# A change to a kernel

A Trainium2 kernel in Tile for eight cores. Each change is traced through the code before it is run; then its result is given, and at the end why.

## The inputs

From the reference program:

~~~python
D_MODEL = 1024
BATCH = 1
SEQ = 1024
DEPTH = 1
CHUNK = 64
Q_BLOCK = 128
HEAD_DIM = 64
DA_HEADS = 4
DA_VDIM = 2 * HEAD_DIM
DA_QK_WIDTH = DA_HEADS * 2 * HEAD_DIM
DA_WIDTH = DA_HEADS * DA_VDIM
SB_HEADS = 8
SB_WIDTH = SB_HEADS * HEAD_DIM
MIX_WIDTH = DA_WIDTH + SB_WIDTH
IN_WIDTH = 2 * DA_QK_WIDTH + DA_WIDTH + 3 * SB_WIDTH
ROPE_THETA = 500000.0
ROPE_DIM = HEAD_DIM // 4
PEER_HEADS = 8
PEER_QDIM = 256
PEER_HALF = PEER_QDIM // 2
N_KEYS = 128
N_EXPERTS = N_KEYS * N_KEYS
PEER_TOPK = 16
PEER_TOKEN_BLOCK = 128
EPS = 1e-6
kernel_name = "hybrid_diffattn_stickbreaking_peer"
_drawn_inputs = setup_float32
def setup_float32(seed: int = 0) -> dict:
    key = jax.random.key(0)
    ks = jax.random.split(key, 12)
    f32 = jnp.float32
    nrm = lambda k, shp, sc: jax.random.normal(k, shp, f32) * sc
    return {
        "x": nrm(ks[0], (BATCH, SEQ, D_MODEL), 1.0),
        "norm1_g": 1.0 + nrm(ks[1], (DEPTH, D_MODEL), 0.02),
        "w_in": nrm(ks[2], (DEPTH, D_MODEL, IN_WIDTH), D_MODEL ** -0.5),
        "da_qk_norm_g": 1.0 + nrm(ks[3], (DEPTH, 2, HEAD_DIM), 0.02),
        "da_lambda": nrm(ks[4], (DEPTH, 4, HEAD_DIM), 0.1),
        "da_subln_g": 1.0 + nrm(ks[5], (DEPTH, DA_VDIM), 0.02),
        "w_out": nrm(ks[6], (DEPTH, MIX_WIDTH, D_MODEL), MIX_WIDTH ** -0.5),
        "norm2_g": 1.0 + nrm(ks[7], (DEPTH, D_MODEL), 0.02),
        "peer_wq": nrm(ks[8], (DEPTH, D_MODEL, PEER_HEADS * PEER_QDIM), D_MODEL ** -0.5),
        "peer_keys": nrm(ks[9], (DEPTH, PEER_HEADS, 2, N_KEYS, PEER_HALF), PEER_HALF ** -0.5),
        "peer_u": nrm(ks[10], (DEPTH, N_EXPERTS, D_MODEL), D_MODEL ** -0.5),
        "peer_v": nrm(ks[11], (DEPTH, N_EXPERTS, D_MODEL), PEER_HEADS ** -0.5),
    }
def setup_float32(seed=0):
    import zlib
    import numpy as np
    out = dict(_drawn_inputs(seed))
    spreads = {}
    factors = {'da_lambda': 126.824, 'da_subln_g': 2.898, 'norm2_g': 4.259}
    for name, (base, spread) in spreads.items():
        noise = np.random.default_rng([zlib.crc32(name.encode()), seed]).standard_normal(out[name].shape)
        drawn = base * np.exp(spread * noise) if base else spread * noise
        out[name] = __import__('jax').numpy.asarray(drawn.astype(out[name].dtype))
    for name, factor in factors.items():
        out[name] = (out[name] * factor).astype(out[name].dtype)
    return out
def setup_inputs():
    return {k: jnp.asarray(v).astype(jnp.bfloat16) for k, v in setup_float32(0).items()}
~~~

## The kernel

This version passes the check below.

~~~python
import math
from contextlib import ExitStack
import ml_dtypes
import numpy as np
from concourse import bass, mybir
from concourse.kernels.custom_comms.mesh import (
    tile_mesh_allgather_device,
    tile_mesh_alltoall_device,
    tile_mesh_reducescatter_device,
)
BF = mybir.dt.bfloat16
F32 = mybir.dt.float32
U32 = mybir.dt.uint32
I32 = mybir.dt.int32
AF = mybir.ActivationFunctionType
OP = mybir.AluOpType
AX = mybir.AxisListType
GROUPS = [list(range(8))]
EPS = 1e-6
NEG = -1e30
def input_shard_spec():
    ax = ("core_a", "core_b", "hbm")
    return {
        "peer_u": (None, ax, None),
        "peer_v": (None, ax, None),
    }
def _consts():
    p = np.arange(128)
    parts = {}
    parts["ident"] = np.eye(128)
    blk = p // 64
    parts["bones"] = (blk[:, None] == blk[None, :]) / 64.0
    rot = np.zeros((128, 128))
    for base in (0, 64):
        for d in range(8):
            rot[base + d + 8, base + d] = -1.0
            rot[base + d, base + d + 8] = 1.0
    parts["rot"] = rot
    parts["msb"] = np.where(p[:, None] >= p[None, :], NEG, 0.0)
    parts["mdq"] = np.where(blk[None, :] > blk[:, None], NEG, 0.0)
    parts["mdk"] = np.where(blk[:, None] > blk[None, :], NEG, 0.0)
    parts["negtri"] = -(p[:, None] >= p[None, :]).astype(np.float32)
    parts["negones"] = -np.ones((128, 128))
    sl, cur = {}, 0
    for k, v in parts.items():
        sl[k] = (cur, cur + v.shape[1])
        cur += v.shape[1]
    data = np.concatenate([v.astype(np.float32) for v in parts.values()], axis=1).astype(ml_dtypes.bfloat16)
    pos = np.arange(1024, dtype=np.float32)
    inv = (1.0 / (500000.0 ** (np.arange(0, 16, 2, dtype=np.float32) / 16))).astype(np.float32)
    ang = pos[None, :] * inv[:, None]
    cs = np.zeros((16, 2, 1024), np.float32)
    for half in (0, 8):
        cs[half : half + 8, 0] = np.cos(ang)
        cs[half : half + 8, 1] = np.sin(ang)
    off = [0, 16, 32, 40] + [48 + 4 * i for i in range(12)]
    rows = np.repeat(p, 16)
    return data, sl, cs, rows.astype(np.float32).astype(ml_dtypes.bfloat16), off
def kernel(tc, ins, outs):
    nc = tc.nc
    out = outs[0]
    x = ins["x"][0]
    w_in = ins["w_in"][0]
    pu = ins["peer_u"][0]
    pv = ins["peer_v"][0]
    cdata, csl, csdata, rowdata, offs = _consts()
    cdram = nc.inline_tensor(cdata, name="kconsts")
    csdram = nc.inline_tensor(csdata, name="krope")
    rowdram = nc.inline_tensor(rowdata, name="krows")
    hdram = nc.dram_tensor("hres_scratch", [128, 1024], F32)
    ncc = cdata.shape[1]
    sy, sc, ve, te, gp = nc.sync, nc.scalar, nc.vector, nc.tensor, nc.gpsimd
    pid = nc.sync.partition_id()
    with ExitStack() as st:
        pers = st.enter_context(tc.sbuf_pool(name="pers", bufs=1))
        cst = pers.tile([128, ncc], BF, name="cst")
        def C(name, lo=0, hi=None):
            a, b = csl[name]
            return cst[:, a + lo : (b if hi is None else a + hi)]
        uT = pers.tile([128, 8, 2048], BF, name="uT")
        wq = pers.tile([128, 8, 2048], BF, name="wq", tag="wqv")
        keysT = pers.tile([128, 1, 2048], BF, name="keysT")
        xn2T = pers.tile([128, 8, 128], BF, name="xn2T")
        hres = pers.tile([128, 1024], F32, name="hres")
        small = pers.tile([128, 64], F32, name="small")
        irep = pers.tile([128, 128, 16], BF, name="irep")
        epsb = pers.tile([128, 1], F32, name="epsb")
        ve.memset(epsb[:], EPS)
        sc.preload_act_table_set("natural_log_exp_and_others")
        with tc.sbuf_pool(name="att", bufs=1) as att, tc.sbuf_pool(name="att2", bufs=2) as att2, tc.psum_pool(name="psa", bufs=2) as psp:
            def ps2(dt=F32, n=1024):
                return psp.tile([128, n], dt, name="ps", tag="ps")
            def ps1(dt=F32, n=512):
                return psp.tile([128, n], dt, name="po", tag="po", bufs=4)
            def pst():
                return psp.tile([128, 512], BF, name="pt", tag="ps")
            g1 = att.tile([128, 8], BF, name="g1")
            gqk = att.tile([128, 1], BF, name="gqk")
            wS = att.tile([128, 8, 448], BF, name="wS")
            xT = att.tile([128, 8, 1024], BF, name="xT", tag="xa")
            lpt = att.tile([128, 256], BF, name="lpt")
            subg = att.tile([128, 128], BF, name="subg")
            g2row = att.tile([128, 1024], BF, name="g2row")
            onesd = att.tile([128, 128], BF, name="onesd")
            wrm = att.tile([128, 512], BF, name="wrm")
            csT = att.tile([128, 2, 1024], F32, name="csT", tag="t_cs")
            xown = att.tile([128, 1024], BF, name="xown")
            wo = att.tile([128, 8, 1024], BF, name="wo")
            a2r = att.tile([128, 8, 192], BF, name="a2r")
            ve.memset(onesd[:], 1.0 / 1024)
            ve.memset(wrm[:], 0.0)
            gp.memset(csT[:, 0, :], 1.0)
            gp.memset(csT[:, 1, :], 0.0)
            cols = [
                (128, 64, 1536 + pid * 64),
                (192, 64, 2048 + pid * 64),
                (0, 64, pid * 64),
                (64, 64, 512 + pid * 64),
                (256, 64, 2560 + pid * 64),
                (320, 128, 1024 + (pid // 2) * 128),
            ]
            with nc.allow_non_contiguous_dma(reason="tiny vectors"):
                sc.dma_start(out=g1[:], in_=ins["norm1_g"][0].rearrange("(c p) -> p c", p=128))
                sc.dma_start(out=gqk[:], in_=ins["da_qk_norm_g"][0].rearrange("a d -> (a d)").unsqueeze(1))
            def load_w(o, n, s):
                sy.dma_start(
                    out=wS[:, :, o : o + n],
                    in_=w_in[:, bass.ds(s, n)].rearrange("(c p) n -> p c n", p=128),
                )
            for o, n, s in cols[:4]:
                load_w(o, n, s)
            for t in range(0, 1024, 512):
                sy.dma_start_transpose(out=xT[:, :, t : t + 512], in_=x[t : t + 512, :])
            sy.dma_start(out=cst[:], in_=cdram[:, :])
            for o, n, s in cols[4:]:
                load_w(o, n, s)
            for o in (0, 64):
                sy.dma_start(out=csT[o : o + 16], in_=csdram[:, :, :])
            sy.dma_start(out=lpt[:], in_=ins["da_lambda"][0].rearrange("a d -> (a d)").partition_broadcast(128))
            sy.dma_start(out=subg[:], in_=ins["da_subln_g"][0].partition_broadcast(128))
            sy.dma_start(out=g2row[:], in_=ins["norm2_g"][0].partition_broadcast(128))
            sy.dma_start_transpose(out=keysT[:], in_=ins["peer_keys"][0].rearrange("h c n d -> (h c n) d"))
            for eb in range(4):
                sy.dma_start_transpose(out=uT[:, :, eb * 512 : eb * 512 + 512], in_=pu[eb * 512 : eb * 512 + 512, :])
            sy.dma_start(out=wo[:], in_=ins["w_out"][0].rearrange("(c p) n -> p c n", p=128))
            sy.dma_start(out=xown[:], in_=x[bass.ds(pid * 128, 128), :])
            wqv = ins["peer_wq"][0].rearrange("(c p) n -> p c n", p=128)
            for grp in range(2):
                sy.dma_start(out=wq[:, :, grp * 1024 : grp * 1024 + 1024], in_=wqv[:, :, grp * 1024 : grp * 1024 + 1024])
            sy.dma_start(out=irep[:].rearrange("p a b -> p (a b)"), in_=rowdram[:].partition_broadcast(128))
            def warm(n):
                pw = ps1()
                for k in range(n):
                    ins_ = te.matmul(pw[:], lhsT=wrm[:, 0:128], rhs=wrm[:], start=True, stop=True)
                    tc.keep_in_program_order(ins_)
            warm(30)
            def fold(eng, lo, hi):
                for c in range(8):
                    eng.tensor_scalar(out=wS[:, c, lo:hi], in0=wS[:, c, lo:hi], scalar1=g1[:, c : c + 1], scalar2=None, op0=OP.mult)
            def chunks(lo):
                r = []
                while lo < 1024:
                    hi = min(1024, (lo // 512 + 1) * 512)
                    r.append((lo, hi))
                    lo = hi
                return r
            def mm(o, l, r, start, stop):
                te.matmul(o, lhsT=l, rhs=r, start=start, stop=stop, skip_group_check=True)
            rbc = att.tile([128, 1024], F32, name="rbc", tag="t_rbc")
            rT = att.tile([128, 8], F32, name="rT")
            qkb = att.tile([128, 2, 1024], BF, name="qkb", tag="t_x")
            qa = att.tile([128, 1024], BF, name="qa")
            ka = att.tile([128, 1024], BF, name="ka")
            gqf = att.tile([128, 1], F32, name="gqf")
            rotg = att.tile([128, 128], BF, name="rotg")
            vAB = att.tile([128, 8, 196], BF, name="vAB")
            a2s = att.tile([128, 8, 192], BF, name="a2s")
            racc = att.tile([128, 1024], BF, name="racc", tag="t_racc")
            nmb = att.tile([128, 8], BF, name="nmb")
            rz = att.tile([128, 8], F32, name="rz")
            toff = [sum(1024 - 128 * bb for bb in range(b)) for b in range(8)]
            tri_n = toff[7] + 128
            def tv(t, b, lo, hi):
                return t[:, toff[b] + lo - b * 128 : toff[b] + hi - b * 128]
            spT = att.tile([128, tri_n], BF, name="spT")
            aT = att.tile([128, tri_n], BF, name="aT")
            qb, kb = qkb[:, 0, :], qkb[:, 1, :]
            gp.memset(qkb[0:64], 0.0)
            gp.memset(qa[64:128, :], 0.0)
            gp.memset(ka[64:128, :], 0.0)
            gp.memset(ka[64:65, :], 1.0)
            gp.memset(vAB[:, :, 192:193], 1.0)
            half = [slice(0, 512), slice(512, 1024)]
            def squares(hf):
                sq = []
                for c2 in range(4):
                    q = att2.tile([128, 2, 512], BF, name=f"sq{c2 % 2}")
                    xs = xT[:, 2 * c2 : 2 * c2 + 2, half[hf]]
                    if c2 % 2 == 0:
                        ve.tensor_mul(out=q[:], in0=xs, in1=xs)
                    else:
                        sc.activation(q[:], xs, AF.Square)
                    sq.append(q)
                return sq
            def stats(hf, sq):
                pss = ps1()
                for k in range(2):
                    ve.tensor_add(out=sq[2 * k][:], in0=sq[2 * k][:], in1=sq[2 * k + 1][:])
                    for c in range(2):
                        te.matmul(pss[:], lhsT=onesd[:], rhs=sq[2 * k][:, c, :], start=k == 0 and c == 0, stop=k == 1 and c == 1)
                return pss
            def stats_out(hf, pss):
                lnr = att2.tile([128, 512], F32, name="lnr")
                sc.activation(lnr[:], pss[:], AF.Ln, bias=epsb[:])
                sc.activation(rbc[:, half[hf]], lnr[:], AF.Exp, scale=-0.5)
            def project(hf, o, pa):
                for c in range(8):
                    te.matmul(pa[:, o * 512 : o * 512 + 512], lhsT=wS[:, c, o * 128 : o * 128 + 128], rhs=xT[:, c, half[hf]], start=c == 0, stop=c == 7)
            def scale_rows(hf, pa):
                ts = half[hf]
                qkr = att2.tile([128, 512], F32, name="qkr")
                ve.tensor_mul(out=qkr[:], in0=pa[:, 0:512], in1=rbc[:, ts])
                qnb = att2.tile([128, 512], BF, name="qnb", tag="sqn")
                sc.copy(qnb[:], qkr[:])
                sqq = att2.tile([128, 512], BF, name="sqq", tag="sqn")
                sc.activation(sqq[:], qkr[:], AF.Square)
                t1 = att2.tile([128, 512], F32, name="t1")
                sc.activation(t1[:], qkr[:], AF.Copy, scale=gqf[:])
                gp.tensor_mul(out=t1[:], in0=t1[:], in1=csT[:, 0, ts])
                return qnb, sqq, t1
            def sb_rows(hf, pa):
                ts = half[hf]
                ve.scalar_tensor_tensor(out=qkb[64:128, 0, ts], in0=pa[0:64, 512:1024], scalar=0.125, in1=rbc[0:64, ts], op0=OP.mult, op1=OP.mult)
                ve.tensor_mul(out=qkb[64:128, 1, ts], in0=pa[64:128, 512:1024], in1=rbc[64:128, ts])
            def head_mm(qnb, sqq):
                pr, pq = ps1(), ps1()
                te.matmul(pr[:], lhsT=rotg[:], rhs=qnb[:], start=True, stop=True)
                te.matmul(pq[:], lhsT=C("bones"), rhs=sqq[:], start=True, stop=True)
                return pr, pq
            def head_rn(pq):
                rn = att2.tile([128, 512], F32, name="rn", tag="lnr")
                sc.activation(rn[:], pq[:], AF.Ln, bias=epsb[:])
                sc.activation(rn[:], rn[:], AF.Exp, scale=-0.5)
                return rn
            def rope(hf, pr, t1):
                t2 = att2.tile([128, 512], F32, name="t2", bufs=1)
                ve.tensor_mul(out=t2[:], in0=pr[:], in1=csT[:, 1, half[hf]])
                ve.tensor_add(out=t1[:], in0=t1[:], in1=t2[:])
            def qk_out(hf, t1, rn):
                ve.tensor_mul(out=qa[0:64, half[hf]], in0=t1[0:64], in1=rn[0:64])
                ve.tensor_mul(out=ka[0:64, half[hf]], in0=t1[64:128], in1=rn[64:128])
            def token_rms(hf):
                dg = att2.tile([128, 4, 128], F32, name="dg", tag="qkr")
                gp.tensor_mul(out=dg[:], in0=rbc[:, half[hf]].rearrange("p (b f) -> p b f", b=4), in1=C("ident").unsqueeze(1).to_broadcast([128, 4, 128]))
                ve.reduce_sum(out=rT[:, hf * 4 : hf * 4 + 4], in_=dg[:], axis=AX.X)
            units = [(6, 7), (4, 5), (3,), (2,), (1,), (0,)]
            def span(u):
                if u == (6, 7):
                    return ps1(), {6: -768, 7: -640}, 0
                if u == (4, 5):
                    return ps2(), {4: -512, 5: -128}, 0
                return ps2(), {u[0]: 0}, u[0] * 128
            def unit_out(t, u, p, p0):
                n = sum(1024 - b * 128 for b in u)
                return t[:, toff[u[0]] : toff[u[0]] + n], p[:, p0 : p0 + n]
            def softplus(u):
                pz, z0, p0 = span(u)
                for b in u:
                    for lo, hi in chunks(b * 128):
                        dg = lo == b * 128
                        o = z0[b]
                        mm(pz[:, lo + o : hi + o], kb[:, b * 128 : b * 128 + 128], qb[:, lo:hi], True, not dg)
                        if dg:
                            mm(pz[:, lo + o : lo + o + 128], C("ident"), C("msb"), False, True)
                dst, src = unit_out(spT, u, pz, p0)
                tc.keep_in_program_order(sc.activation(dst, src, AF.Softplus))
            def rowmax(i):
                pS = ps2() if i >= 4 else ps1()
                kend = i * 128 + 128
                for lo, hi in ((0, min(512, kend)), (512, kend)):
                    if hi <= lo:
                        continue
                    dg = lo <= i * 128 < hi
                    mm(pS[:, lo:hi], qa[:, i * 128 : i * 128 + 128], ka[:, lo:hi], True, not dg)
                    if dg:
                        mm(pS[:, i * 128 : kend], C("ident"), C("mdq"), False, True)
                ve.tensor_reduce(out=nmb[:, i : i + 1], in_=pS[:, 0:kend], axis=AX.X, op=OP.max, negate=True)
            def maxrow(hf):
                pm = ps1()
                for i in range(4):
                    mm(pm[64:65, i * 128 : i * 128 + 128], nmb[:, hf * 4 + i : hf * 4 + i + 1], C("ident"), True, True)
                ve.tensor_copy(qa[64:65, half[hf]], pm[64:65, :])
            def values(b):
                pv_ = ps1()
                for c in range(8):
                    te.matmul(pv_[:, 0:192], lhsT=xT[:, c, b * 128 : b * 128 + 128], rhs=wS[:, c, 256:448], start=c == 0, stop=c == 7)
                sc.activation(vAB[:, b, 0:192], pv_[:, 0:192], AF.Copy, scale=rT[:, b : b + 1])
            def sb_weights(u):
                pz, z0, p0 = span(u)
                for b in reversed(u):
                    if b < 7:
                        lo = (b + 1) * 128
                        if b == 6:
                            ve.tensor_copy(racc[:, lo:], tv(spT, 7, lo, 1024))
                        else:
                            ve.tensor_copy(racc[:, lo : lo + 128], tv(spT, b + 1, lo, lo + 128))
                            ve.tensor_add(out=racc[:, lo + 128 :], in0=racc[:, lo + 128 :], in1=tv(spT, b + 1, lo + 128, 1024))
                    o = z0[b]
                    for lo, hi in chunks(b * 128):
                        dg = lo == b * 128
                        mm(pz[:, lo + o : hi + o], kb[:, b * 128 : b * 128 + 128], qb[:, lo:hi], True, False)
                        if dg:
                            mm(pz[:, lo + o : lo + o + 128], C("ident"), C("msb"), False, False)
                        rl = max(lo, (b + 1) * 128)
                        mm(pz[:, lo + o : hi + o], C("negtri"), tv(spT, b, lo, hi), False, rl >= hi)
                        if rl < hi:
                            mm(pz[:, rl + o : hi + o], C("negones"), racc[:, rl:hi], False, True)
                dst, src = unit_out(aT, u, pz, p0)
                sc.activation(dst, src, AF.Exp)
            def da_exp(u):
                pS, z0, p0 = span(u)
                for b in u:
                    o = z0[b]
                    for lo, hi in chunks(b * 128):
                        dg = lo == b * 128
                        mm(pS[:, lo + o : hi + o], ka[:, b * 128 : b * 128 + 128], qa[:, lo:hi], True, not dg)
                        if dg:
                            mm(pS[:, lo + o : lo + o + 128], C("ident"), C("mdk"), False, True)
                dst, src = unit_out(pT, u, pS, p0)
                sc.activation(dst, src, AF.Exp, scale=0.125)
            MS = mybir.EngineType
            with tc.manual_schedule(engines={MS.Activation, MS.DVE, MS.Pool, MS.PE}):
                fold(ve, 0, 256)
                ve.tensor_copy(gqf[:], gqk[:])
                pa0 = ps2()
                project(0, 0, pa0)
                pss = stats(0, squares(0))
                stats_out(0, pss)
                project(0, 1, pa0)
                pa1 = ps2()
                project(1, 0, pa1)
                sq = squares(1)
                ve.tensor_scalar(out=rotg[:], in0=C("rot"), scalar1=gqf[:], scalar2=None, op0=OP.mult)
                qnb, sqq, t10 = scale_rows(0, pa0)
                pr0, pq0 = head_mm(qnb, sqq)
                pss = stats(1, sq)
                stats_out(1, pss)
                project(1, 1, pa1)
                rn0 = head_rn(pq0)
                sb_rows(0, pa0)
                rope(0, pr0, t10)
                fold(ve, 256, 448)
                qnb, sqq, t11 = scale_rows(1, pa1)
                sb_rows(1, pa1)
                pr1, pq1 = head_mm(qnb, sqq)
                rn1 = head_rn(pq1)
            with tc.manual_schedule(engines={MS.Activation, MS.DVE, MS.Pool}):
                qk_out(0, t10, rn0)
                rope(1, pr1, t11)
                qk_out(1, t11, rn1)
                for u in units:
                    softplus(u)
                sc.preload_act_table_set("natural_log_exp_and_others")
                for i in range(4):
                    rowmax(i)
                maxrow(0)
                token_rms(0)
                token_rms(1)
                sb_weights(units[0])
                values(0)
                rowmax(4)
                values(1)
                sb_weights(units[1])
                rowmax(5)
                values(2)
                values(3)
                rowmax(6)
                sb_weights(units[2])
                values(4)
                rowmax(7)
                maxrow(1)
                for k in range(3):
                    sb_weights(units[3 + k])
                    values(5 + k)
                lpr = att.tile([128, 128], F32, name="lpr")
                lv = lpt[:].rearrange("p (a b d) -> p a b d", a=2, b=2)
                ve.tensor_mul(out=lpr[:].rearrange("p (a d) -> p a d", a=2), in0=lv[:, :, 0, :], in1=lv[:, :, 1, :])
                ls = small[:, 0:2]
                ve.reduce_sum(out=ls, in_=lpr[:].rearrange("p (a d) -> p a d", a=2), axis=AX.X)
                le = small[:, 2:4]
                sc.activation(le, ls, AF.Exp)
                neglam = small[:, 4:5]
                ve.tensor_tensor(out=neglam, in0=le[:, 1:2], in1=le[:, 0:1], op=OP.subtract)
                ve.tensor_scalar(out=neglam, in0=neglam, scalar1=-0.2, scalar2=None, op0=OP.add)
                ve.tensor_scalar(out=subg[:], in0=subg[:], scalar1=0.8, scalar2=None, op0=OP.mult)
                pT = att.tile([128, tri_n], BF, name="pT", tag="xa")
                for u in reversed(units):
                    da_exp(u)
                po = psp.tile([128, 8, 64], F32, name="pv", tag="po", bufs=4)
                for i in range(8):
                    for b in range(i + 1):
                        mm(po[:, i, :], tv(aT, b, i * 128, i * 128 + 128), vAB[:, b, 0:64], b == 0, b == i)
                ve.tensor_copy(a2s[:, :, 0:64], po[:])
                for i0, i1 in ((0, 3), (3, 6), (6, 8)):
                    po = ps1()
                    pv3 = po[:, 0:387].rearrange("p (i f) -> p i f", i=3)[:, 0 : i1 - i0, :]
                    for i in range(i0, i1):
                        for b in range(i + 1):
                            mm(pv3[:, i - i0, :], tv(pT, b, i * 128, i * 128 + 128), vAB[:, b, 64:193], b == 0, b == i)
                    ve.reciprocal(rz[:, i0:i1], pv3[:, :, 128])
                    ve.tensor_tensor(out=a2s[:, i0:i1, 64:192], in0=pv3[:, :, 0:128], in1=rz[:, i0:i1].unsqueeze(2).to_broadcast([128, i1 - i0, 128]), op=OP.mult)
            tile_mesh_alltoall_device(tc, a2r[:], a2s[:], replica_groups=GROUPS)
            warm(8)
            mixT = att.tile([128, 8, 128], BF, name="mixT")
            pt = pst()
            mixb = att.tile([128, 512], BF, name="mixb")
            sc.copy(mixb[:].rearrange("p (h f) -> p h f", h=8), a2r[:, :, 0:64])
            for c in range(4):
                te.transpose(pt[:, c * 128 : c * 128 + 128], mixb[:, c * 128 : c * 128 + 128], C("ident"))
            sc.copy(mixT[:, 4:8, :].rearrange("p c t -> p (c t)"), pt[:])
            ph = [ps1(), ps1()]
            for d in range(2):
                for c in range(4, 8):
                    mm(ph[d][:], mixT[:, c, :], wo[:, c, d * 512 : d * 512 + 512], c == 4, False)
            oa = att.tile([128, 4, 128], F32, name="oa", tag="t_oa")
            rv = a2r[:].rearrange("p (h c) f -> p h c f", c=2)
            ve.scalar_tensor_tensor(out=oa[:], in0=rv[:, :, 1, 64:192], scalar=neglam, in1=rv[:, :, 0, 64:192], op0=OP.mult, op1=OP.add)
            oasq = att.tile([128, 4, 128], F32, name="oasq", tag="t_racc")
            ms = small[:, 8:12]
            for h in range(2):
                sc.activation(oasq[:, h, :], oa[:, h, :], AF.Square, accum_out=ms[:, h : h + 1])
            ve.tensor_mul(out=oasq[:, 2:4], in0=oa[:, 2:4], in1=oa[:, 2:4])
            ve.reduce_sum(out=ms[:, 2:4], in_=oasq[:, 2:4], axis=AX.X)
            sc.activation(ms, ms, AF.Ln, scale=1.0 / 128, bias=epsb[:])
            sc.activation(ms, ms, AF.Exp, scale=-0.5)
            mix = att.tile([128, 512], BF, name="mix")
            ve.tensor_tensor(out=oa[:], in0=oa[:], in1=subg[:].unsqueeze(1).to_broadcast([128, 4, 128]), op=OP.mult)
            pt = pst()
            for h in range(4):
                hs = slice(h * 128, h * 128 + 128)
                if h % 2 == 0:
                    ve.tensor_scalar(out=mix[:, hs], in0=oa[:, h, :], scalar1=ms[:, h : h + 1], scalar2=None, op0=OP.mult)
                else:
                    sc.activation(mix[:, hs], oa[:, h, :], AF.Copy, scale=ms[:, h : h + 1])
                te.transpose(pt[:, hs], mix[:, hs], C("ident"))
            ve.tensor_copy(mixT[:, 0:4, :].rearrange("p c t -> p (c t)"), pt[:])
            hsq = att.tile([128, 1024], BF, name="hsq", tag="t_rbc")
            hg = att.tile([128, 1024], F32, name="hg", tag="t_cs")
            ss = small[:, 12:15]
            for d in range(2):
                sl = slice(d * 512, d * 512 + 512)
                for c in range(4):
                    mm(ph[d][:], mixT[:, c, :], wo[:, c, sl], False, c == 3)
                ve.tensor_add(out=hres[:, sl], in0=ph[d][:], in1=xown[:, sl])
                sc.activation(hsq[:, sl], hres[:, sl], AF.Square, accum_out=ss[:, d : d + 1])
                (gp if d == 0 else ve).tensor_mul(out=hg[:, sl], in0=hres[:, sl], in1=g2row[:, sl])
            ve.tensor_add(out=ss[:, 2:3], in0=ss[:, 0:1], in1=ss[:, 1:2])
            rs = ss[:, 2:3]
            sc.activation(rs, rs, AF.Ln, scale=1.0 / 1024, bias=epsb[:])
            sc.activation(rs, rs, AF.Exp, scale=-0.5)
            warm(10)
            xn = att.tile([128, 1024], BF, name="xn", tag="t_x")
            for d in range(2):
                sl = slice(d * 512, d * 512 + 512)
                pt = pst()
                if d == 0:
                    ve.tensor_scalar(out=xn[:, sl], in0=hg[:, sl], scalar1=rs, scalar2=None, op0=OP.mult)
                else:
                    sc.activation(xn[:, sl], hg[:, sl], AF.Copy, scale=rs)
                for c in range(4 * d, 4 * d + 4):
                    te.transpose(pt[:, (c % 4) * 128 : (c % 4) * 128 + 128], xn[:, c * 128 : c * 128 + 128], C("ident"))
                dst = xn2T[:, 4 * d : 4 * d + 4, :].rearrange("p c t -> p (c t)")
                if d == 0:
                    ve.tensor_copy(dst, pt[:])
                else:
                    sc.copy(dst, pt[:])
        pb = st.enter_context(tc.sbuf_pool(name="peer", bufs=1))
        psp = st.enter_context(tc.psum_pool(name="psb", bufs=2))
        def psq(dt=F32, n=512):
            return psp.tile([128, n], dt, name="ps", tag="ps", bufs=4)
        def psu():
            return psp.tile([128, 1024], F32, name="pu", tag="pu")
        xnall = pb.tile([128, 8, 8, 128], BF, name="xnall")
        hid = pb.tile([128, 16, 1024], BF, name="hid")
        idxT = pb.tile([128, 3, 128], BF, name="idxT")
        hq = pb.tile([128, 8, 128], F32, name="hq")
        tile_mesh_allgather_device(tc, xnall[:].rearrange("p r c t -> p r (c t)"), xn2T[:].rearrange("p c t -> p (c t)"), "R P F -> S P R F", replica_groups=GROUPS)
        sy.dma_start(out=hdram[:, :], in_=hres[:])
        with tc.sbuf_pool(name="rt", bufs=1) as rt:
            cdec = rt.tile([128, 4096], BF, name="cdec")
            for a in range(16):
                gp.memset(cdec[:, a * 128 : a * 128 + 128], float(offs[a]))
                gp.memset(cdec[:, 2048 + a * 128 : 2176 + a * 128], float(a))
            qT = rt.tile([128, 2, 16, 128], BF, name="qT")
            scs = rt.tile([128, 16, 128], F32, name="scs")
            def scores(grp):
                pk = psq()
                for j in range(4):
                    bl = grp * 4 + j
                    for lv_ in range(2):
                        mm(pk[:, j * 128 : j * 128 + 128], qT[:, lv_, bl, :], keysT[:, 0, bl * 128 : bl * 128 + 128], lv_ == 0, lv_ == 1)
                sc.copy(scs[:, grp * 4 : grp * 4 + 4, :].rearrange("p a t -> p (a t)"), pk[:])
            for grp in range(4):
                pq = psq()
                for j in range(4):
                    for c in range(8):
                        bl = grp * 4 + j
                        mm(pq[:, j * 128 : j * 128 + 128], wq[:, c, bl * 128 : bl * 128 + 128], xn2T[:, c, :], c == 0, c == 7)
                qh = qT[:, 0, grp * 4 : grp * 4 + 4, :].rearrange("p a t -> p (a t)")
                sc.copy(qh, pq[:])
                ve.tensor_tensor(out=qT[:, 1, grp * 4 : grp * 4 + 4, :].rearrange("p a t -> p (a t)"), in0=pq[:], in1=qh, op=OP.subtract)
                if grp:
                    scores(grp - 1)
            scores(3)
            vS = pers.tile([128, 16, 1024], BF, name="vS", tag="wqv")
            sy.dma_start(out=vS[:], in_=pv.rearrange("(b p) d -> p b d", p=128))
            vals = rt.tile([128, 16, 16], F32, name="vals")
            idx = rt.tile([128, 16, 16], U32, name="idx")
            for bl in range(16):
                s = scs[:, bl, :]
                ve.max(out=vals[:, bl, 0:8], in_=s)
                ve.max_index(out=idx[:, bl, 0:8], in_max=vals[:, bl, 0:8], in_values=s)
                ve.match_replace(out=s, in_to_replace=vals[:, bl, 0:8], in_values=s, imm_value=-3e38)
                ve.max(out=vals[:, bl, 8:16], in_=s)
                ve.max_index(out=idx[:, bl, 8:16], in_max=vals[:, bl, 8:16], in_values=s)
            vv = vals[:].rearrange("p (h c) k -> p h c k", c=2)
            v1, v2 = vv[:, :, 0, :], vv[:, :, 1, :]
            cand = rt.tile([128, 8, 96], F32, name="cand")
            for a in range(4):
                nb = 16 if a < 2 else 8
                o = a * 16 if a < 2 else 32 + (a - 2) * 8
                ve.tensor_tensor(out=cand[:, :, o : o + nb], in0=v2[:, :, 0:nb], in1=v1[:, :, a : a + 1].to_broadcast([128, 8, nb]), op=OP.add)
            for b in range(4):
                ve.tensor_tensor(
                    out=cand[:, :, 48:96].rearrange("p h (a b) -> p h a b", b=4)[:, :, :, b],
                    in0=v1[:, :, 4:16],
                    in1=v2[:, :, b : b + 1].to_broadcast([128, 8, 12]),
                    op=OP.add,
                )
            idf = rt.tile([128, 16, 16], BF, name="idf")
            gp.tensor_copy(idf[:], idx[:])
            iv = idf[:].rearrange("p (h c) k -> p h c k", c=2)
            di = rt.tile([128, 8, 16], BF, name="di")
            gp.tensor_copy(di[:, :, 0:1], iv[:, :, 0, 0:1])
            gp.tensor_tensor(out=di[:, :, 1:16], in0=iv[:, :, 0, 1:16], in1=iv[:, :, 0, 0:15], op=OP.subtract)
            rep = rt.tile([128, 2, 16, 128], BF, name="rep")
            for h in range(8):
                gp.tensor_copy(rep[:, 0, :, h * 16 : h * 16 + 16], di[:, h, :].unsqueeze(2).to_broadcast([128, 16, 16]))
                gp.tensor_copy(rep[:, 1, :, h * 16 : h * 16 + 16], iv[:, h, 1, :].unsqueeze(2).to_broadcast([128, 16, 16]))
            best = rt.tile([128, 8, 16], F32, name="best")
            ci = rt.tile([128, 8, 16], U32, name="ci")
            for h in range(8):
                s = cand[:, h, :]
                ve.max(out=best[:, h, 0:8], in_=s)
                ve.max_index(out=ci[:, h, 0:8], in_max=best[:, h, 0:8], in_values=s)
                ve.match_replace(out=s, in_to_replace=best[:, h, 0:8], in_values=s, imm_value=-3e38)
                ve.max(out=best[:, h, 8:16], in_=s)
                ve.max_index(out=ci[:, h, 8:16], in_max=best[:, h, 8:16], in_values=s)
            gx = rt.tile([128, 8, 16], F32, name="gx")
            ve.tensor_tensor(out=gx[:], in0=best[:], in1=best[:, :, 0:1].to_broadcast([128, 8, 16]), op=OP.subtract)
            sc.activation(gx[:].rearrange("p h k -> p (h k)"), gx[:].rearrange("p h k -> p (h k)"), AF.Exp)
            lst = rt.tile([128, 3, 128], BF, name="lst")
            cb = rt.tile([128, 128], BF, name="cb")
            cif = ci[:].rearrange("p h k -> p (h k)")
            ve.tensor_copy(cb[:], cif)
            w1 = rt.tile([128, 128], F32, name="w1")
            w2 = rt.tile([128, 128], F32, name="w2")
            ve.tensor_scalar(out=w1[:], in0=cb[:], scalar1=48.0, scalar2=4.0, op0=OP.is_lt, op1=OP.mult)
            ve.tensor_scalar(out=w2[:], in0=cb[:], scalar1=32.0, scalar2=8.0, op0=OP.is_lt, op1=OP.mult)
            wi = rt.tile([128, 128], U32, name="wi")
            ve.scalar_tensor_tensor(out=wi[:], in0=w1[:], scalar=3.0, in1=w2[:], op0=OP.add, op1=OP.add)
            ve.tensor_tensor(out=wi[:], in0=wi[:], in1=cif, op=OP.bitwise_and)
            bb = rt.tile([128, 128], BF, name="bb")
            ve.tensor_copy(bb[:], wi[:])
            for side in range(2):
                src = cb if side == 0 else bb
                mk = rt.tile([128, 16, 128], BF, name="mk", tag="mk")
                ve.tensor_tensor(
                    out=mk[:],
                    in0=src[:].unsqueeze(1).to_broadcast([128, 16, 128]),
                    in1=cdec[:, side * 2048 : side * 2048 + 2048].rearrange("p (a k) -> p a k", a=16),
                    op=OP.is_ge if side == 0 else OP.is_equal,
                )
                ve.tensor_mul(out=mk[:], in0=mk[:], in1=rep[:, side])
                m2 = rt.tile([128, 8, 128], BF, name="m2", tag="m2")
                ve.tensor_add(out=m2[:], in0=mk[:, 0::2, :], in1=mk[:, 1::2, :])
                m3 = rt.tile([128, 4, 128], BF, name="m3", tag="m3")
                ve.tensor_add(out=m3[:], in0=m2[:, 0::2, :], in1=m2[:, 1::2, :])
                m4 = rt.tile([128, 2, 128], BF, name="m4", tag="m4")
                ve.tensor_add(out=m4[:], in0=m3[:, 0::2, :], in1=m3[:, 1::2, :])
                ve.tensor_add(out=lst[:, side, :], in0=m4[:, 0, :], in1=m4[:, 1, :])
            gs = small[:, 16:24]
            ve.reduce_sum(out=gs, in_=gx[:], axis=AX.X)
            ve.reciprocal(gs, gs)
            ve.tensor_tensor(out=lst[:, 2, :].rearrange("p (h k) -> p h k", h=8), in0=gx[:], in1=gs.unsqueeze(2).to_broadcast([128, 8, 16]), op=OP.mult)
            pl = psq(BF)
            for a in range(3):
                te.transpose(pl[:, a * 128 : a * 128 + 128], lst[:, a, :], C("ident"))
            ve.tensor_copy(idxT[:].rearrange("p a t -> p (a t)"), pl[:, 0:384])
        gt = st.enter_context(tc.sbuf_pool(name="gt", bufs=2))
        def gates(q):
            gsend = gt.tile([128, 128, 32], BF, name="gsend")
            grecv = gt.tile([128, 8, 512], BF, name="grecv", bufs=4)
            for g in range(2):
                t0 = q * 32 + g * 16
                def col(a):
                    return idxT[:, a, t0 : t0 + 16].unsqueeze(1).to_broadcast([128, 128, 16])
                o1 = gt.tile([128, 128, 16], BF, name="o1")
                o2 = gt.tile([128, 128, 16], BF, name="o2")
                ve.tensor_tensor(out=o2[:], in0=irep[:], in1=col(1), op=OP.is_equal)
                ve.tensor_tensor(out=o1[:], in0=irep[:], in1=col(0), op=OP.is_equal)
                ve.tensor_mul(out=o1[:], in0=o1[:], in1=col(2))
                for t4 in range(4):
                    pg = psq()
                    for tt in range(4):
                        mm(pg[:, tt * 128 : tt * 128 + 128], o2[:, :, t4 * 4 + tt], o1[:, :, t4 * 4 + tt], True, True)
                    sc.copy(gsend[:, :, g * 16 + t4 * 4 : g * 16 + t4 * 4 + 4], pg[:].rearrange("p (t i) -> p i t", t=4))
            tile_mesh_alltoall_device(tc, grecv[:], gsend[:].rearrange("p (s i) t -> p s (i t)", s=8), replica_groups=GROUPS, stream="gates")
            return grecv
        def apply(q, grecv):
            for i4 in range(4):
                sl = slice(i4 * 4, i4 * 4 + 4)
                for g in range(2):
                    gv = grecv[:].rearrange("p r (i g t) -> p g i r t", i=16, g=2)[:, g]
                    lo = (2 * q + g) * 128
                    hv = hid[:, :, lo : lo + 128].rearrange("p i (r t) -> p i r t", r=8)
                    ve.tensor_mul(out=hv[:, sl], in0=hv[:, sl], in1=gv[:, sl])
        grecvs = [gates(q) for q in range(4)]
        for eb in range(16):
            pu_ = psu()
            for th in range(2):
                for c in range(8):
                    te.matmul(pu_[:, th * 512 : th * 512 + 512], lhsT=uT[:, c, eb * 128 : eb * 128 + 128], rhs=xnall[:, th * 4 : th * 4 + 4, c, :], start=c == 0, stop=c == 7)
            sc.activation(hid[:, eb, :].rearrange("p (q r t) -> p r q t", q=8, r=8), pu_[:].rearrange("p (r q t) -> p r q t", r=8, q=8), AF.Gelu)
            if eb == 0:
                tc.keep_in_program_order(sc.dma_start(out=hq[:], in_=hdram[:, :].rearrange("(q t) (a f) -> (t a) q f", q=8, a=8)))
        for q in range(4):
            apply(q, grecvs[q])
        io = pers.tile([128, 16384], BF, name="io", tag="uT")
        parts = io[:, 0:8192]
        evs = io[:, 8192:16384]
        ov = out[0].rearrange("(r q t) (a f) -> q (t a) r f", r=8, q=8, a=8)
        with tc.manual_schedule(engines={mybir.EngineType.Pool}):
            for g0, ng in [(g, 1) for g in range(8)]:
                part = parts[:, g0 * 1024 : (g0 + ng) * 1024].rearrange("p (a g f) -> p a g f", a=8, g=ng)
                for g in range(ng):
                    po = [psq(), psq()]
                    order = [(eb, d) for eb in range(16) for d in range(2)]
                    if g0 + g == 7:
                        order = [(eb, d) for d in range(2) for eb in range(16)]
                    for eb, d in order:
                        l = hid[:, eb, (g0 + g) * 128 : (g0 + g) * 128 + 128]
                        mm(po[d][:], l, vS[:, eb, d * 512 : d * 512 + 512], eb == 0, eb == 15)
                    for d in range(2):
                        pv2 = po[d][:].rearrange("p (a f) -> p a f", a=4)
                        dst = part[:, 4 * d : 4 * d + 4, g, :]
                        if d == 0:
                            ve.tensor_copy(dst, pv2)
                        else:
                            sc.copy(dst, pv2)
                n = ng * 128
                red = gt.tile([128, 256], BF, name="red")
                tile_mesh_reducescatter_device(tc, red[:, 0:n], part.rearrange("p a g f -> p (a g f)"), "R (S t) (a e) -> S (t a) e", sizes={"t": 16, "a": 8}, replica_groups=GROUPS)
                fo = gt.tile([128, 256], BF, name="fo")
                gp.tensor_add(out=fo[:, 0:n], in0=red[:, 0:n], in1=hq[:, g0 : g0 + ng, :].rearrange("p g f -> p (g f)"))
                ev = evs[:, g0 * 1024 : (g0 + ng) * 1024].rearrange("p (r e) -> p r e", r=8)
                tile_mesh_allgather_device(tc, ev, fo[:, 0:n], "R P F -> S P R F", replica_groups=GROUPS, stream="out")
                for g in range(ng):
                    sy.dma_start(out=ov[g0 + g], in_=ev[:, :, g * 128 : g * 128 + 128])
~~~

## The check

Each version is built for the chip and then run in the instruction-level simulator with its race detector on. The run must end, and the outputs must be finite and agree with the reference within bounds. A version can fail by a data race, a semaphore race, a deadlock, NaN or inf, wrong values, a read of memory that it has not written, or a refusal by the build. The simulator fills memory that was never written with NaN and refuses most reads of bytes that still belong to an earlier tile. Tile gives a tile its slot at its first write; tiles of one tag take their slots in the order in which the code first writes them, while other ready work may be reordered; a deadlock over slots is found when the kernel is built.

## Change 1, to the kernel above

~~~diff
--- before.py
+++ after.py
@@ -97,7 +97,7 @@
             g1 = att.tile([128, 8], BF, name="g1")
             gqk = att.tile([128, 1], BF, name="gqk")
             wS = att.tile([128, 8, 448], BF, name="wS")
-            xT = att.tile([128, 8, 1024], BF, name="xT", tag="xa")
+            xT = pers.tile([128, 8, 1024], BF, name="xT", tag="xa")
             lpt = att.tile([128, 256], BF, name="lpt")
             subg = att.tile([128, 128], BF, name="subg")
             g2row = att.tile([128, 1024], BF, name="g2row")
@@ -147,7 +147,6 @@
             wqv = ins["peer_wq"][0].rearrange("(c p) n -> p c n", p=128)
             for grp in range(2):
                 sy.dma_start(out=wq[:, :, grp * 1024 : grp * 1024 + 1024], in_=wqv[:, :, grp * 1024 : grp * 1024 + 1024])
-            sy.dma_start(out=irep[:].rearrange("p a b -> p (a b)"), in_=rowdram[:].partition_broadcast(128))
             def warm(n):
                 pw = ps1()
                 for k in range(n):
@@ -329,6 +328,8 @@
                 dst, src = unit_out(pT, u, pS, p0)
                 sc.activation(dst, src, AF.Exp, scale=0.125)
             MS = mybir.EngineType
+            cx = ExitStack()
+            cc = cx.enter_context(tc.collective(replica_groups=GROUPS, shared_outs=[a2r[:]], sems=1))
             with tc.manual_schedule(engines={MS.Activation, MS.DVE, MS.Pool, MS.PE}):
                 fold(ve, 0, 256)
                 ve.tensor_copy(gqf[:], gqk[:])
@@ -393,7 +394,7 @@
                 ve.tensor_tensor(out=neglam, in0=le[:, 1:2], in1=le[:, 0:1], op=OP.subtract)
                 ve.tensor_scalar(out=neglam, in0=neglam, scalar1=-0.2, scalar2=None, op0=OP.add)
                 ve.tensor_scalar(out=subg[:], in0=subg[:], scalar1=0.8, scalar2=None, op0=OP.mult)
-                pT = att.tile([128, tri_n], BF, name="pT", tag="xa")
+                pT = pers.tile([128, tri_n], BF, name="pT", tag="xa")
                 for u in reversed(units):
                     da_exp(u)
                 po = psp.tile([128, 8, 64], F32, name="pv", tag="po", bufs=4)
@@ -409,8 +410,14 @@
                             mm(pv3[:, i - i0, :], tv(pT, b, i * 128, i * 128 + 128), vAB[:, b, 64:193], b == 0, b == i)
                     ve.reciprocal(rz[:, i0:i1], pv3[:, :, 128])
                     ve.tensor_tensor(out=a2s[:, i0:i1, 64:192], in0=pv3[:, :, 0:128], in1=rz[:, i0:i1].unsqueeze(2).to_broadcast([128, i1 - i0, 128]), op=OP.mult)
-            tile_mesh_alltoall_device(tc, a2r[:], a2s[:], replica_groups=GROUPS)
-            warm(8)
+            inc = cc.remote_dma_broadcast_einops(a2r[:], a2s[:], remote_sem=cc.sems[0], rearrange="R P S F -> S P R F")
+            cc.wait_inc(cc.sems[0], inc, acquire=[a2r[:]])
+            cx.close()
+            warm(9)
+            xnall = pers.tile([128, 8, 8, 128], BF, name="xnall", tag="xa")
+            xnf = xnall[:].rearrange("p r c t -> p r (c t)")
+            cx = ExitStack()
+            cc = cx.enter_context(tc.collective(replica_groups=GROUPS, shared_outs=[xnf], sems=1, stream="ag"))
             mixT = att.tile([128, 8, 128], BF, name="mixT")
             pt = pst()
             mixb = att.tile([128, 512], BF, name="mixb")
@@ -444,6 +451,7 @@
                     sc.activation(mix[:, hs], oa[:, h, :], AF.Copy, scale=ms[:, h : h + 1])
                 te.transpose(pt[:, hs], mix[:, hs], C("ident"))
             ve.tensor_copy(mixT[:, 0:4, :].rearrange("p c t -> p (c t)"), pt[:])
+            warm(2)
             hsq = att.tile([128, 1024], BF, name="hsq", tag="t_rbc")
             hg = att.tile([128, 1024], F32, name="hg", tag="t_cs")
             ss = small[:, 12:15]
@@ -480,11 +488,12 @@
             return psp.tile([128, n], dt, name="ps", tag="ps", bufs=4)
         def psu():
             return psp.tile([128, 1024], F32, name="pu", tag="pu")
-        xnall = pb.tile([128, 8, 8, 128], BF, name="xnall")
         hid = pb.tile([128, 16, 1024], BF, name="hid")
         idxT = pb.tile([128, 3, 128], BF, name="idxT")
         hq = pb.tile([128, 8, 128], F32, name="hq")
-        tile_mesh_allgather_device(tc, xnall[:].rearrange("p r c t -> p r (c t)"), xn2T[:].rearrange("p c t -> p (c t)"), "R P F -> S P R F", replica_groups=GROUPS)
+        inc = cc.remote_dma_broadcast_einops(xnf, xn2T[:].rearrange("p c t -> p (c t)"), remote_sem=cc.sems[0], repeat="R P F -> S P R F")
+        cc.wait_inc(cc.sems[0], inc, acquire=[xnf])
+        cx.close()
         sy.dma_start(out=hdram[:, :], in_=hres[:])
         with tc.sbuf_pool(name="rt", bufs=1) as rt:
             cdec = rt.tile([128, 4096], BF, name="cdec")
@@ -633,6 +642,7 @@
                     te.matmul(pu_[:, th * 512 : th * 512 + 512], lhsT=uT[:, c, eb * 128 : eb * 128 + 128], rhs=xnall[:, th * 4 : th * 4 + 4, c, :], start=c == 0, stop=c == 7)
             sc.activation(hid[:, eb, :].rearrange("p (q r t) -> p r q t", q=8, r=8), pu_[:].rearrange("p (r q t) -> p r q t", r=8, q=8), AF.Gelu)
             if eb == 0:
+                tc.keep_in_program_order(sc.dma_start(out=irep[:].rearrange("p a b -> p (a b)"), in_=rowdram[:].partition_broadcast(128)))
                 tc.keep_in_program_order(sc.dma_start(out=hq[:], in_=hdram[:, :].rearrange("(q t) (a f) -> (t a) q f", q=8, a=8)))
         for q in range(4):
             apply(q, grecvs[q])
~~~

### Trace

1. The diff, hunk by hunk.
 - Hunk 1: `xT` moves from pool `att` to `pers`, tag "xa", shape [128, 8, 1024] BF, 16384 bytes per partition.
 - Hunk 2: the `sy.dma_start` that fills `irep` from `rowdram` is removed from the prologue.
 - Hunk 3: a `tc.collective` with `shared_outs=[a2r[:]]` and `sems=1` is opened before the first manual schedule.
 - Hunk 4: `pT` moves to `pers`, tag "xa", 4608 columns.
 - Hunk 5: the library all-to-all becomes `remote_dma_broadcast_einops` plus `wait_inc`; `warm(8)` becomes `warm(9)`; `xnall` is made in `pers` under tag "xa"; a second collective, stream "ag", opens over it.
 - Hunk 6: `warm(2)` is added before the output projection's second half.
 - Hunk 7: the old `xnall` in `pb` goes, and the library all-gather becomes the open-coded send, wait and close.
 - Hunk 8: an `irep` load on the Activation queue is added inside the `eb` loop at `eb == 0`.

2. Tag "xa" in `pers`. `pers` has `bufs=1`, so the tag has one slot, sized to the largest tile. `xT` is 8*1024*2 = 16384 bytes. `pT` has `toff[7] + 128` = 4480 + 128 = 4608 columns, 9216 bytes. `xnall` is 8*8*128*2 = 16384 bytes. In the first phase `att` loses 16384 bytes and `pers` gains them; in the second, `pb` loses `xnall`'s 16384 and `pers` holds them. Both phases keep their sum.

3. Order of the three tiles in that slot. `xT` is first written by `dma_start_transpose`. Its last readers are `values(b)`, ending with `values(7)` from `values(5 + k)` at k = 2. `pT` is first written by `da_exp`, later in the code, and last read by the `mm(pv3...)` calls. `xnall` is created after those. Can a peer write `xnall` while this core still reads `pT`? The bytes arrive only from `remote_dma_broadcast_einops(xnf, ...)`, under a collective that names `xnf` in `shared_outs` and is opened after `pT`'s last reads. The handshake inside `tc.collective` is not printed, so the sender's wait on peers' readiness cannot be read here. The declaration is placed where it can protect the slot: after `pT` is dead in the code's order.

4. The all-to-all. `a2s` is [128, 8, 192] and the pattern is "R P S F -> S P R F", so core R's slice S lands in core S at column block R of `a2r`, which is also [128, 8, 192]. The later reader treats the eight blocks as source ranks: `a2r[:, :, 0:64]` viewed with h = 8, and `rv` as (h c). Shape and meaning agree with the all-to-all. The reads sit after `cc.wait_inc(cc.sems[0], inc, acquire=[a2r[:]])`, and `acquire` names the bytes read. `a2s` is fully written before the send: columns 0:64 by `tensor_copy`, 64:192 for i in (0,3), (3,6), (6,8).

5. Does the early opening of the first collective over `a2r` hurt? Nothing reads `a2r` between the opening and the wait. `cx.close()` comes before the second `cx` is built, so the two collectives do not overlap in the code. The second uses stream "ag" and its own semaphore.

6. The all-gather. `xn2T` viewed as [128, 1024] goes to `xnf` [128, 8, 1024] by "R P F -> S P R F", the same string as the removed call. The two writers of `xn2T` are the `ve.tensor_copy` and `sc.copy` into `dst` for d = 0 and 1, both earlier. The `eb` loop's matmuls read `xnall[:, th * 4 : th * 4 + 4, c, :]` after `acquire=[xnf]`. The name `xnall` is defined once, before use.

7. `warm(2)` and the "po" tag, 4 slots. At that point `ph` holds two banks in open accumulation: `mm(..., c == 4, False)` started them. `warm(2)` calls `ps1()` for one further [128, 512] F32 tile, one bank. `warm(9)` ran earlier with one slot, and its tile has no later reader. Three of four slots are held at most. Could `start=True` in the warm matmul clear `ph`'s bits? The Trainium skill, on PSUM, says that `first_mm` clears the written bits of only the bank holding the output; the warm tile has its own bank, so `ph` keeps its sums.

8. `irep`. Which instructions touch it now? Creation: `irep = pers.tile([128, 128, 16], BF, name="irep")`. Readers: `ve.tensor_tensor(out=o2[:], in0=irep[:], in1=col(1), op=OP.is_equal)` and the same for `o1`, both in `gates(q)`. The only writer left is the `sc.dma_start(out=irep...)` under `if eb == 0:`. No memset or other copy writes it in the printed code.

9. Where do the readers stand? `grecvs = [gates(q) for q in range(4)]` is a list comprehension evaluated in full before `for eb in range(16):`. q = 0 traces, for g = 0 and 1, four reads of `irep`; q = 1, 2 and 3 trace twelve more. All sixteen are traced before the `eb` loop starts. The `eb == 0` load is traced after the first Gelu, so it comes after every read of `irep` in program order.

10. Could scheduling place the load first? Dependences are recorded from the traced order: a read followed by a write of the same tile is a write-after-read, so the load must wait for the sixteen compares. `keep_in_program_order` pins it further. No later read of `irep` exists after the load; the 4096 bytes per partition that it brings are used by nobody.

11. What do the compares read at q = 0, g = 0? The slot of `irep` has received no byte, so `in0=irep[:]` is memory never written, filled with NaN in the simulator, or a tile that has no slot yet, since a slot comes with the first write. If values did flow, equality with NaN would give zeros in `o1` and `o2` and empty gates. The read of unwritten memory comes before any such value reaches an output.

12. The neighbouring `hq` load is unchanged in content, and `hdram` is written earlier by `sy.dma_start(out=hdram[:, :], in_=hres[:])`. The added load merely sits ahead of it on the Activation queue.

13. Weighing. Tags, space, the two open-coded exchanges and the extra warm matmuls close on the printed lines, apart from the collective's inner handshake. The `irep` fault is certain on every schedule, because its only write is ordered after its only reads. The forecast is a failure by reading memory that was never written, at the first compare in `gates(0)`. A refusal at build time over the unplaced tile is the lesser alternative.

Verdict before the run: it reads memory that it has not written, or goes out of bounds (chance of passing: 3 in 100).

### Result

The version read memory that it had not written, or went out of bounds.

~~~text
concourse.bass_interp.WorkerFailure: Worker process crashed during simulation: 1 (exit code 1), 2 (exit code 1), 3 (exit code 1), 4 (exit code 1), 5 (exit code 1), 6 (exit code 1), 7 (exit code 1), 8 (exit code 1)
Worker 1 raised RuntimeError: Attempt to read data for sbuf tensor irep_106 (id: 13) accessed memory that's uninitialized
(The other workers' errors are in this exception's `raised`, and on stderr.)
~~~

## Trying a fix

Steps 8 to 11 hold: the message's uninitialized `irep_106` is `irep`, read on all eight workers, 1 to 8, by compares traced in `gates(q)` before its only load at `eb == 0`. The load must precede `grecvs`, still on the Activation queue.

~~~diff
--- before.py
+++ after.py
@@ -635,4 +635,5 @@
                     hv = hid[:, :, lo : lo + 128].rearrange("p i (r t) -> p i r t", r=8)
                     ve.tensor_mul(out=hv[:, sl], in0=hv[:, sl], in1=gv[:, sl])
+        tc.keep_in_program_order(sc.dma_start(out=irep[:].rearrange("p a b -> p (a b)"), in_=rowdram[:].partition_broadcast(128)))
         grecvs = [gates(q) for q in range(4)]
         for eb in range(16):
@@ -643,5 +644,4 @@
             sc.activation(hid[:, eb, :].rearrange("p (q r t) -> p r q t", q=8, r=8), pu_[:].rearrange("p (r q t) -> p r q t", r=8, q=8), AF.Gelu)
             if eb == 0:
-                tc.keep_in_program_order(sc.dma_start(out=irep[:].rearrange("p a b -> p (a b)"), in_=rowdram[:].partition_broadcast(128)))
                 tc.keep_in_program_order(sc.dma_start(out=hq[:], in_=hdram[:, :].rearrange("(q t) (a f) -> (t a) q f", q=8, a=8)))
         for q in range(4):
~~~

The load is now traced before all sixteen compares, so each waits for it. It fills all 2048 columns of `irep`, adds no bytes and waits on no earlier reader. The failed compares also needed `idxT`, which depends on the all-to-all, so that exchange had already delivered. A second fault could still hide in the open-coded all-gather into the "xa" slot or in the later matmuls. That risk is modest. Chance of passing: 88 in 100.

The patched version passed the check.

The run confirms that the load traced ahead of `gates` cures the read; the patched version was not run on a chip. It gives up only the load's place in the `eb` loop and keeps the Activation queue. Right after the `hdram` store is another place, untried. The cause reads "on all eight workers", but the printed error is "Worker 1 raised RuntimeError"; the other seven show only exit codes.

## Why change 1 failed

Tile orders conflicting accesses to a tile as the code traces them, so a write traced after the reads stays behind them. Before the change, the prologue's load wrote `irep` ahead of any compare.

A chip could be harmed too: the compares would use whatever bytes SBUF held, so the gates could be wrong (not run).

The trace in hindsight. The forecast before the first run was right. Steps 8 to 10 decided it.

Step 7 holds: `pt = pst()` uses tag "ps", and of the four "po" allocations `warm(9)`, the two `ph` tiles and `warm(2)`, the first has no reader and its matmuls, kept in program order, come before those of `warm(2)`, so three are live there; four would still fit.

Steps 3 and 13 left the collective's handshake to unprinted lines. The patched version passes with both exchanges and the "xa" sharing unchanged, which closes those doubts for the simulator only. The alternative of a build refusal is settled: the build went through.

To carry over. When a change moves the only load of a constant tile later, list every reader and check that the load is traced before the first of them, counting loops and comprehensions that run in full earlier; Tile keeps a later-traced write behind those reads.
